# A change to a kernel

A Trainium2 kernel in Tile. Each change is traced through the code before it is run; then its result is given, and at the end why.

## The inputs

From the reference program:

~~~python
D_MODEL = 1024
BATCH = 1
SEQ = 512
DEPTH = 2
N_META = 16
POOL_WIDTH = D_MODEL // 2
POOL_WINDOWS = (2, 4, 8, 16)
POOL_GROUPS = len(POOL_WINDOWS)
POOL_GROUP_DIM = POOL_WIDTH // POOL_GROUPS
N_HEADS = 8
QK_NOPE_DIM = 64
QK_ROPE_DIM = 32
QK_HEAD_DIM = QK_NOPE_DIM + QK_ROPE_DIM
V_HEAD_DIM = 64
MLA_WIDTH = N_HEADS * V_HEAD_DIM
KV_LORA_RANK = 256
Q_LORA_RANK = 768
ROPE_THETA = 10000.0
NORM_EPS = 1e-6
Q_BLOCK = 128
MASK_VALUE = -1e30
IN_SPLITS = (POOL_WIDTH, POOL_WIDTH, Q_LORA_RANK, KV_LORA_RANK, QK_ROPE_DIM, MLA_WIDTH, D_MODEL, D_MODEL)
D_IN = sum(IN_SPLITS)
IN_SPLIT_POINTS = tuple(int(v) for v in np.cumsum(IN_SPLITS)[:-1])
DEPTH_2 = 1
N_ATTN_HEADS = 8
SUB_HEAD_DIM = 64
V_HEAD_DIM_2 = 2 * SUB_HEAD_DIM
ATTN_WIDTH = N_ATTN_HEADS * V_HEAD_DIM_2
LAMBDA_BASE = 0.8
LAMBDA_AMP = 0.6
LAMBDA_RATE = 0.3
LRU_WIDTH = 1024
LRU_BLOCKS = 8
LRU_BLOCK_DIM = LRU_WIDTH // LRU_BLOCKS
CONV_WIDTH = 4
CONV_PAD_LEFT = (CONV_WIDTH - 1) // 2
LRU_C = 8.0
def setup_inputs(seed=0):
    out = dict(first_inputs(seed))
    for name, value in second_inputs(seed + 1).items():
        if name != "x":
            out[name + "_2"] = value
    return out
def setup_inputs(seed=0):
    import zlib
    import numpy as np
    out = dict(_drawn_inputs(seed))
    spreads = {}
    factors = {'norm_gain': 3.384,
     'pool_scale': 7.432,
     'q_a_norm_gain': 8.0,
     'kv_a_norm_gain': 8.0,
     'q_norm_gain': 8.0,
     'k_norm_gain': 8.0,
     'b_gates_2': 47.126,
     'q_norm_gain_2': 24.272,
     'k_norm_gain_2': 12.934,
     'attn_subln_gain_2': 109.695,
     'lru_ba_2': 200.0,
     'lru_bi_2': 200.0,
     'norm2_gain_2': 9.779,
     'b_group_router_2': 34.634,
     'b_expert_router_2': 44.8,
     'norm1_gain_2': 3.254,
     'lambda_q1_2': 6.163,
     'lambda_k1_2': 5.797,
     'lambda_k2_2': 5.626,
     'conv_w_2': 27.728,
     'conv_b_2': 64.0,
     'lru_wa_2': 45.512,
     'lru_wi_2': 43.408,
     'lru_lambda_2': 41.824,
     'w_lru_o_2': 8.0}
    for name, (base, spread) in spreads.items():
        noise = np.random.default_rng([zlib.crc32(name.encode()), seed]).standard_normal(out[name].shape)
        drawn = base * np.exp(spread * noise) if base else spread * noise
        out[name] = __import__('jax').numpy.asarray(drawn.astype(out[name].dtype))
    for name, factor in factors.items():
        out[name] = (out[name] * factor).astype(out[name].dtype)
    return out
~~~

## The kernel

This version passes the check below. Parts that the changes do not touch are left out, as marked.

~~~python
import math
from contextlib import ExitStack, nullcontext
from functools import partial
from itertools import chain
import numpy as np
import concourse.bass as bass
import concourse.tile as tile
from concourse import mybir
F32 = mybir.dt.float32
F32R = mybir.dt.float32r
BF16 = mybir.dt.bfloat16
I32 = mybir.dt.int32
# ... lines 13 to 16 left out
P = 128
D = 1024
KD = D // P
SEQ = 512
META = 16
T = META + SEQ
DEPTH = 2
EPS = 1e-6
POOL_WINDOWS = (2, 4, 8, 16)
HEADS = 8
# ... lines 27 to 35 left out
NT = len(TOK)
FULL = [(0, T // 2), (T // 2, T // 2)]
REAL = [(META, SEQ)]
Q_TILES = [(True, 0), (False, 0), (False, 2), (True, 4), (False, 4), (False, 6)]
# ... lines 40 to 48 left out
class Weights:
# ... lines 50 to 62 left out
    def get(self, i):
        if i in self.split:
            return self.split.pop(i)
# ... lines 66 to 71 left out
class Later:
    def __init__(self, kb, name, n, width=T, dt=F32):
# ... lines 74 to 84 left out
class SquareSums:
    def __init__(self, kb, acc, o, toks, kt):
        self.kb, self.acc, self.o, self.toks, self.kt = kb, acc, o, toks, kt
        self.sum = kb.pair("sum", F32)[:, 0] if toks is TOK2 else kb.med.tile([P, T], F32, name="z", bufs=4)
        self.live = {0: self.sum}
    def tile(self, k):
        if k not in self.live:
            self.live[k] = self.kb.med.tile([P, T], F32, name="sq")
        return self.live[k]
    def done(self, k, off):
        sq = self.live.pop(k)
        self.off = off
        if k:
            self.kb.nc.gpsimd.tensor_tensor(self.sum[:, off:], self.sum[:, off:], sq[:, off:], op=ALU.add)
    def finish(self, acc=None):
        sq = self.sum[:, self.off:] if self.toks is TOK2 else self.sum
        if acc is not None:
            self.acc, self.kb.fresh = acc, True
        self.kb.col_sums(self.acc, self.o, sq, self.toks)
class Builder:
    def __init__(self, tc, A):
        self.tc, self.nc, self.A = tc, tc.nc, A
    def split(self, pool, src, F, th, tl, cap, urgent=True, hpool=None):
        nc = self.nc
        lo = nc.vector
        H = (hpool or pool).tile([P, cap], F32R, name=th)
        L = pool.tile([P, cap], F32R, name=tl)
        with self.tc.high_priority() if urgent else nullcontext():
            nc.scalar.copy(H[:, :F], src)
            lo.tensor_tensor(L[:, :F], src, H[:, :F].bitcast(F32), op=ALU.subtract)
# ... lines 115 to 139 left out
    def pool(self, name, bufs, space=None, side=None):
        kw = {}
        if space is not None:
            kw["space"] = space
        if side is not None:
            kw["side"] = side
        return self.tc.tile_pool(name=name, bufs=bufs, reuse_waits="tile", **kw)
    def pair(self, name, dt, shape=(P, 2, T)):
        return self.big.tile(list(shape), dt, name=f"{name}{self.uid()}", tag="A")
    def tiles(self, name, n, dt=F32):
        out = []
        for i in range(0, n, 2):
            t = self.pair(name, dt)
            out += [t[:, 0], t[:, 1]]
        return out[:n]
    def uid(self):
        self.n = getattr(self, "n", 0) + 1
        return self.n
    def banks(self, stack, name, *counts):
        return [stack.enter_context(self.pool(f"{name}{i}", n, bass.MemoryType.PSUM)) for i, n in enumerate(counts)]
    def psum(self):
        return self.ps.tile([P, 512], F32, name="mm")
    def fm_steps(self, w, kt, mts, xH, xL, cols, evac):
        per = max(1, 1024 // (kt * P))
        cur = None
        for m in range(mts):
            if m % per == 0:
                cur = w.get(m // per)
            wH, wL = [t.rearrange("p (m k c) -> p m k c", m=per, k=kt)[:, m % per] for t in cur]
            for c0, n in cols:
                ps = self.psum()
                for k in range(kt):
                    self.mm3(ps[:, :n], wH[:, k], wL[:, k], xH[k][:, c0:c0 + n], xL[k][:, c0:c0 + n],
                             k == 0, k == kt - 1)
                evac(m, ps[:, :n], c0, n)
            yield
    def fm(self, *a):
        for _ in self.fm_steps(*a):
            pass
    def bcast_cols(self, cols, tiles, out, name):
        nc = self.nc
        o = 0
        for lo in range(0, len(tiles), 4):
            grp = tiles[lo:lo + 4]
            ps = self.psum()
            q = 0
            for j, n in grp:
                nc.tensor.matmul(ps[:, q:q + n], cols[:n, j:j + 1].to_broadcast([n, P]), self.ident[:n, :n],
                                 start=True, stop=True)
                q += n
            nc.vector.tensor_copy(out[:, o:o + q], ps[:, :q])
            o += q
    def const(self):
        nc, cp, G = self.nc, self.cp, self.nc.gpsimd
        self.ident = cp.tile([P, P], F32, name="ident")
        self.ones = cp.tile([P, 2], F32, name="ones")
        jp = cp.tile([P, P], F32, name="jp")
# ... lines 197 to 210 stand in the diff
        self.ident_b = cp.tile([P, P], BF16, name="ident_b")
        G.tensor_copy(self.ident_b, self.ident)
        self.mask_b = cp.tile([P, P], BF16, name="mask_b")
        G.tensor_scalar(self.mask_b, jp, 0.0, NEG, op0=ALU.is_lt, op1=ALU.mult)
        self.mask_m = cp.tile([META, META], F32, name="mask_m")
        G.tensor_scalar(self.mask_m, jp[:META, :META], 0.0, NEG, op0=ALU.is_gt, op1=ALU.mult)
        self.rcnt = cp.tile([P, 16], F32, name="rcnt")
        nc.gpsimd.iota(self.rcnt, pattern=[[1, 16]], base=1, channel_multiplier=0, allow_small_or_imprecise_dtypes=True)
        nc.vector.reciprocal(self.rcnt, self.rcnt)
    def rope1_tables(self):
        nc, cp, A = self.nc, self.cp, self.A
        buf = self.pair("trig", F32).rearrange("p a b -> p (a b)")
        o = [0]
        def take(n, dt=F32):
            t = buf[:, o[0]:o[0] + n]
            o[0] += n
            return t if dt == F32 else t.bitcast(dt)
        def grid():
            return take(NT * 16).rearrange("p (j c) -> p j c", j=NT)
        pi = take(4, I32)
        nc.sync.dma_start(pi, A["positions"])
        pos = take(NT)
        nc.gpsimd.iota(pos[:, 0:1], pattern=[[0, 1]], base=0, channel_multiplier=1,
                       allow_small_or_imprecise_dtypes=True)
        nc.vector.tensor_copy(pos[:, 1:], pi)
        nc.vector.tensor_scalar(pos[:, 1:], pos[:, 1:], float(META), None, op0=ALU.add)
        inv = take(16)
        nc.sync.dma_start(inv, A["inv_freq"].partition_broadcast(P))
        ang, turns, r, ra, sin, cos = [grid() for _ in range(6)]
        for j in range(NT):
            nc.vector.tensor_scalar(ang[:, j], inv, pos[:, j:j + 1], None, op0=ALU.mult)
        magic = 1.5 * 2.0 ** 23
        nc.vector.tensor_scalar(turns, ang, 1.0 / (2 * math.pi), magic, op0=ALU.mult, op1=ALU.add)
        nc.vector.tensor_scalar(turns, turns, -magic, None, op0=ALU.add)
        rest = 2 * math.pi
        src = ang
        for i in range(4):
            if i < 3:
                e = math.floor(math.log2(rest)) - 9
                part = math.floor(rest / 2.0 ** e) * 2.0 ** e
            else:
                part = float(np.float32(rest))
            rest -= part
            nc.vector.scalar_tensor_tensor(r, turns, -part, src, op0=ALU.mult, op1=ALU.add)
            src = r
        lim = 3.1415925
        nc.vector.tensor_scalar(r, r, lim, -lim, op0=ALU.min, op1=ALU.max)
        nc.scalar.activation(sin, r, AF.Sin)
        nc.vector.tensor_scalar(ra, r, -1.0, None, op0=ALU.mult)
        nc.vector.tensor_tensor(ra, ra, r, op=ALU.min)
        nc.vector.tensor_scalar(ra, ra, math.pi / 2, None, op0=ALU.add)
        nc.scalar.activation(cos, ra, AF.Sin)
        self.TC, self.TS = {}, {}
        for l in range(DEPTH):
            g = self.sm.tile([P, ROPE], F32, name="g_k")
            nc.sync.dma_start(g, A["k_norm_gain"][l, 0, NOPE:].partition_broadcast(P))
            C = self.sm.tile([P, NT, ROPE], F32, name=f"TC{l}")
# ... lines 268 to 283 left out
        self.TQ = [self.sm.tile([P, T], F32, name=f"TQ{f}") for f in range(2)]
        def rows():
            for f in range(2):
                for j, (t0, n) in enumerate(TOK):
# ... lines 288 to 291 left out
    def prologue(self, gain, tiles, off, toks, tag):
        nc = self.nc
        V, S = nc.vector, nc.scalar
# ... lines 295 to 298 left out
        def split(k, x):
            S.activation(xH[k], x[:, off:], AF.Copy, scale=gain[:, k:k + 1])
            V.scalar_tensor_tensor(xL[k], x[:, off:], gain[:, k:k + 1], xH[k].bitcast(F32), op0=ALU.mult, op1=ALU.subtract)
# ... lines 302 to 305 left out
    def col_sums(self, acc, o, sq, toks):
        for j in sorted((j for j in range(len(toks)) if toks[j][1]), key=lambda j: -toks[j][1]):
            t0, n = toks[j]
            self.nc.tensor.matmul(acc[:n, o + j:o + j + 1], sq[:, t0:t0 + n], self.ones[:, 0:1],
                                  start=self.fresh, stop=True, skip_group_check=True)
            self.fresh = False
    def layer(self, l, pro, squares, w_ckv):
        nc, A, tc = self.nc, self.A, self.tc
        V, S, E = nc.vector, nc.scalar, nc.tensor
        big, med, sm = self.big, self.med, self.sm
        q_cols = FULL if l == 0 else REAL
        q0 = 0 if l == 0 else META
        q_tok = list(range(NT)) if l == 0 else list(range(1, NT))
        wi = {k: Weights(self, A["w_" + k][l], 1024, 2) for k in W1 if k not in ("k_rope", "c_kv")}
        xH, xL, acc, _, ssx = pro
        gqa = self.col("gqa", A["q_a_norm_gain"][l], KQ)
        gkva = self.col("gkva", A["kv_a_norm_gain"][l], KKV)
        psc = self.col("psc", A["pool_scale"][l], 4)
        gk = self.col("gk96", A["k_gain"][l], 1)
        gq = self.col("gq96", A["q_gain"][l], 1)
        V.tensor_tensor(gk, gk, gq, op=ALU.mult)
        def sums(o):
            sums_of[o].finish()
            s = sm.tile([P, NT], F32, name=f"cols{o}")
            V.memset(s[:, 0:1], 1.0)
            if o < 10 or l == 0:
                V.tensor_copy(s[:META, 0:1], acc[:META, o:o + 1])
            V.tensor_copy(s[:, 1:NT], acc[:, o + 1:o + NT])
            return s
        sums_of = {0: ssx}
        def ev_lat(dst, gain, o, kt, toks):
            ss = SquareSums(self, acc, o, toks, kt)
            sums_of[o] = ss
            def ev(m, ps, c0, n):
                sl = slice(c0, c0 + n)
                S.activation(ss.tile(m)[:, sl], ps, AF.Square)
                S.activation(dst[0][m][:, sl], ps, AF.Copy, scale=gain[:, m:m + 1])
                V.scalar_tensor_tensor(dst[1][m][:, sl], ps, gain[:, m:m + 1], dst[0][m][:, sl].bitcast(F32),
                                       op0=ALU.mult, op1=ALU.subtract)
                if c0 + n == T:
                    ss.done(m, 0 if toks[0][1] else META)
            return ev
        ckvH, ckvL = self.tiles("ckvH", KKV, F32R), self.tiles("ckvL", KKV, F32R)
        self.fm(w_ckv, KD, KKV, xH, xL, FULL, ev_lat((ckvH, ckvL), gkva, 5, KKV, TOK))
        for square in squares:
            square()
        cqH, cqL = self.tiles("cqH", KQ, F32R), self.tiles("cqL", KQ, F32R)
        qtoks = TOK if l == 0 else [(0, 0)] + TOK[1:]
        if l == 0:
            rope_rows = self.rope1_tables()
        steps = self.fm_steps(wi["c_q"], KD, KQ, xH, xL, q_cols, ev_lat((cqH, cqL), gqa, 10, KQ, qtoks))
        for _ in range(3):
            next(steps)
        sx = sums(0)
        vx = sm.tile([P, NT], F32, name="vx")
        V.tensor_scalar(vx, sx, 1.0 / D, EPS, op0=ALU.mult, op1=ALU.add)
        inv = sm.tile([P, NT], F32, name="inv")
        self.rsqrt(inv, vx, [P, NT], sm)
        epsx = sm.tile([P, NT], F32, name="epsx")
        V.tensor_scalar(epsx, vx, EPS, None, op0=ALU.mult)
        skv = sums(5)
        r2kv = sm.tile([P, NT], F32, name="r2kv")
        V.scalar_tensor_tensor(skv, skv, 1.0 / 256, epsx, op0=ALU.mult, op1=ALU.add)
        self.rsqrt(r2kv, skv, [P, NT], sm)
        for _ in steps:
# ... lines 371 to 379 stand in the diff
        w.load(0)
        src = w.raw[0][:, :KD * ROPE].rearrange("p (k c) -> p k c", k=KD)
        wkr = self.wp.tile([P, KD, 2, ROPE], F32R, name="wkr", tag="wh")
        S.copy(wkr[:, :, 0], src)
        V.tensor_tensor(wkr[:, :, 1], src, wkr[:, :, 0].bitcast(F32), op=ALU.subtract)
        wkr = wkr.rearrange("p k h c -> p k (h c)")
        kr = med.tile([2 * ROPE, T], F32, name="sq")
        for c0, n in FULL:
            ps = self.psum()
            for k in range(KD):
                for i, x in enumerate((xH, xL)):
                    E.matmul(ps[:2 * ROPE, :n], wkr[:, k], x[k][:, c0:c0 + n], start=k == i == 0,
                             stop=k == KD - 1 and i == 1)
            S.copy(kr[:, c0:c0 + n], ps[:2 * ROPE, :n])
        kpe = sm.tile([P, NT, ROPE], F32, name="kpe")
        V.memset(kpe[:, 0], 0.0)
        ps = self.psum()
        for j, (t0, n) in enumerate(TOK):
            E.matmul(ps[:n, j * ROPE:(j + 1) * ROPE], kr[:, t0:t0 + n], self.fold, start=True, stop=True)
        V.tensor_scalar(kpe[:META, 0], ps[:META, :ROPE], inv[:META, 0:1], None, op0=ALU.mult)
        V.tensor_tensor(kpe[:, 1:], ps[:, ROPE:NT * ROPE].rearrange("p (j c) -> p j c", c=ROPE),
                        inv[:, 1:, None].to_broadcast([P, NT - 1, ROPE]), op=ALU.mult)
        rot = sm.tile([P, NT, ROPE], F32, name="rot")
        tmp = sm.tile([P, NT, ROPE], F32, name="ropetmp")
        TCk, TSk = self.TC[l], self.TS[l]
        V.tensor_tensor(rot, kpe, TCk, op=ALU.mult)
        V.tensor_tensor(tmp[:, :, :16], kpe[:, :, 16:], TSk[:, :, :16], op=ALU.mult)
        V.tensor_tensor(tmp[:, :, 16:], kpe[:, :, :16], TSk[:, :, 16:], op=ALU.mult)
        V.tensor_tensor(rot, rot, tmp, op=ALU.add)
        tor = tmp
        nc.gpsimd.tensor_copy(tor[:, :, :16], rot[:, :, 16:])
        nc.gpsimd.tensor_copy(tor[:, :, 16:], rot[:, :, :16])
# ... lines 412 to 417 stand in the diff
            t = self.pair("vt", F32, (P, 2, SEQ))
            vt += [t[:, 0], t[:, 1]]
        wkv = Weights(self, A["w_kv_b"][l], 1024, 2)
        sk = sm.tile([P, NT, HEADS], F32, name="sk")
        V.memset(sk[:, 0], 1.0)
        for hf in range(2):
            wH, wL = [t.rearrange("p (k c) -> p k c", k=KKV) for t in wkv.get(hf)]
            hs = slice(4 * hf, 4 * hf + 4)
            for j, (t0, n) in enumerate(TOK):
                ps = self.psum()
                for k in range(KKV):
                    self.mm3(ps[:n], ckvH[k][:, t0:t0 + n], ckvL[k][:, t0:t0 + n], wH[:, k], wL[:, k],
                             k == 0, k == KKV - 1)
                p4 = ps[:n].rearrange("p (h c) -> p h c", h=4)
                S.activation(km[j][:n, hs, :NOPE], p4[:, :, :NOPE], AF.Copy, scale=r2kv[:n, j:j + 1])
                V.tensor_scalar(vt[j][:n, hf * 256:(hf + 1) * 256].rearrange("p (h c) -> p h c", h=4),
                                p4[:, :, NOPE:], r2kv[:n, j:j + 1], None, op0=ALU.mult)
                sqk = med.tile([P, 4, NOPE], F32, name="sqk", tag="pr")
                S.activation(sqk[:n], km[j][:n, hs, :NOPE], AF.Square)
                V.tensor_reduce(sk[:n, j, hs], sqk[:n], axis=AX.X, op=ALU.add)
        V.tensor_tensor(sk, sk, skr[:, :, None].to_broadcast([P, NT, HEADS]), op=ALU.add)
        V.tensor_scalar(sk, sk, 1.0 / QK, EPS, op0=ALU.mult, op1=ALU.add)
        r3k = sm.tile([P, NT, HEADS], F32, name="r3k")
        self.rsqrt(r3k, sk, [P, NT, HEADS], sm)
        for j, (t0, n) in enumerate(TOK):
            r3 = r3k[:n, j, :, None]
            V.tensor_tensor(km[j][:n, :, :NOPE], km[j][:n, :, :NOPE], r3.to_broadcast([n, HEADS, NOPE]), op=ALU.mult)
            for c, t in ((NOPE, rot), (QK, tor)):
                V.tensor_tensor(km[j][:n, :, c:c + ROPE], t[:n, j, None, :].to_broadcast([n, HEADS, ROPE]),
                                r3.to_broadcast([n, HEADS, ROPE]), op=ALU.mult)
        qT = [self.pair("qT", F32, (P, 2, T)) for _ in range(4)]
        live = {}
# ... lines 450 to 456 stand in the diff
                for i in range(4):
                    h = h0 + i
                    rows = slice(i * ROPE, (i + 1) * ROPE)
                    for f, r in enumerate((NOPE, QK)):
                        V.tensor_tensor(qT[h // 2][r:r + ROPE, h % 2, sl], ps[rows], self.TQ[f][rows, sl], op=ALU.mult)
            else:
# ... lines 463 to 481 stand in the diff
        def k_steps():
            for j in [*range(1, NT), 0]:
                t0, n = TOK[j]
                for h0 in (0, 4):
                    ps = self.psum()
                    for i in range(4):
                        E.transpose(ps[:, i * n:(i + 1) * n], km[j][:n, h0 + i, :], self.ident[:n, :n])
                    for i in (0, 2):
                        dst = kT[(h0 + i) // 2][:, :, t0:t0 + n]
                        src = ps[:, i * n:(i + 2) * n].rearrange("p (h t) -> p h t", h=2)
                        if i:
                            V.tensor_scalar(dst, src, gk, None, op0=ALU.mult)
                        else:
                            S.activation(dst, src, AF.Copy, scale=gk)
                yield
        u = self.tiles("u", 4)
        def ev_u(m, ps, c0, n):
            V.tensor_tensor(u[m][:, c0:c0 + n], ps, inv_b[:, c0:c0 + n], op=ALU.mult)
        def ev_silu2(dst):
            def ev(m, ps, c0, n):
                z = dst[m][:, c0:c0 + n]
                th = med.tile([P, T], F32, name="z", bufs=4)
                V.tensor_tensor(z, ps, inv_b[:, c0:c0 + n], op=ALU.mult)
                S.activation(th[:, :n], z, AF.Tanh, scale=0.5)
                V.scalar_tensor_tensor(z, th[:, :n], 1.0, z, op0=ALU.add, op1=ALU.mult)
            return ev
        szm = self.tiles("szm", 4)
        z_steps = self.fm_steps(wi["z_mla"], KD, 4, xH, xL, q_cols, ev_silu2(szm))
# ... lines 510 to 522 stand in the diff
            E.transpose(ps[:n, j * HEADS:(j + 1) * HEADS], qss[:, t0:t0 + n], self.ident[:HEADS, :HEADS])
        if l == 0:
            V.tensor_copy(sb[:META, 0], ps[:META, :HEADS])
        V.tensor_copy(sb[:, 1:], ps[:, HEADS:NT * HEADS].rearrange("p (j h) -> p j h", h=HEADS))
        r3q = sm.tile([P, NT, HEADS], F32, name="r3q")
        V.scalar_tensor_tensor(sb, sb, 1.0 / QK, eq[:, :, None].to_broadcast([P, NT, HEADS]), op0=ALU.mult, op1=ALU.add)
        self.rsqrt(r3q, sb, [P, NT, HEADS], sm)
        V.tensor_scalar(r3q, r3q, SCALE1, None, op0=ALU.mult)
        for _ in zip(z_steps, k_steps):
            pass
        def fillers():
            yield from self.fm_steps(wi["u_pool"], KD, 4, xH, xL, FULL, ev_u)
            zs = self.tiles("zs", 4)
            yield from self.fm_steps(wi["z_pool"], KD, 4, xH, xL, q_cols, ev_silu2(zs))
            G = nc.gpsimd
            def zt(dt=F32):
                return med.tile([P, T], dt, name="z", bufs=4)
            pp = self.pair("means", F32)
            def mix(g):
                w = POOL_WINDOWS[g]
                s, d, i = u[g], 1, 0
                while d < w:
                    s2 = pp[:, i]
                    i = 1 - i
                    G.tensor_copy(s2[:, :d], s[:, :d])
                    G.tensor_tensor(s2[:, d:], s[:, d:], s[:, :T - d], op=ALU.add)
                    s, d = s2, 2 * d
                x = pp[:, i]
                G.tensor_scalar(x[:, q0:], s[:, q0:], 1.0 / w, None, op0=ALU.mult)
                if l == 0:
                    G.tensor_tensor(x[:, :w - 1], s[:, :w - 1], self.rcnt[:, :w - 1], op=ALU.mult)
                G.tensor_tensor(u[g][:, q0:], x[:, q0:], u[g][:, q0:], op=ALU.subtract)
            def ev_gmla(m, ps, c0, n):
                sl = slice(c0, c0 + n)
                z = zt()
                V.tensor_tensor(z[:, :n], ps, inv_b[:, sl], op=ALU.mult)
                S.activation(gm[m][:, sl], z[:, :n], AF.Tanh, scale=0.5)
            for g in range(4):
                mix(g)
            gates = self.fm_steps(wi["g_mla"], KD, KD, xH, xL, q_cols, ev_gmla)
            wgH, wgL = Weights(self, A["pool_w_group"][l], 512, 1).get(0)
            wgH = wgH.rearrange("p (g c) -> p g c", g=4)
            wgL = wgL.rearrange("p (g c) -> p g c", g=4)
            for g in range(4):
                next(gates)
                yield
                mH, mL = zt(F32R), zt(F32R)
                S.copy(mH[:, q0:], u[g][:, q0:])
                V.tensor_tensor(mL[:, q0:], u[g][:, q0:], mH[:, q0:].bitcast(F32), op=ALU.subtract)
                next(gates)
                yield
                for c0, n in q_cols:
                    sl = slice(c0, c0 + n)
                    ps = self.psum()
                    self.mm3(ps[:, :n], wgH[:, g], wgL[:, g], mH[:, sl], mL[:, sl], True, True)
                    yp = zt()
                    V.scalar_tensor_tensor(yp[:, :n], ps[:, :n], psc[:, g:g + 1], zs[g][:, sl], op0=ALU.mult, op1=ALU.mult)
                    S.activation(ypH[g][:, sl], yp[:, :n], AF.Copy, scale=0.5)
                    V.scalar_tensor_tensor(ypL[g][:, sl], yp[:, :n], 0.5, ypH[g][:, sl].bitcast(F32),
                                           op0=ALU.mult, op1=ALU.subtract)
            def ev_copy(m, ps, c0, n):
                S.copy(part[m][:, c0:c0 + n], ps)
            yield from self.fm_steps(Weights(self, A["pool_w_up"][l], 1024, 2), 4, KD, [ypH[g] for g in range(4)],
                                     [ypL[g] for g in range(4)], q_cols, ev_copy)
            def ev_gpool(m, ps, c0, n):
                sl = slice(c0, c0 + n)
                z = zt()
                V.tensor_tensor(z[:, :n], ps, inv_b[:, sl], op=ALU.mult)
                S.activation(z[:, :n], z[:, :n], AF.Tanh, scale=0.5)
                V.scalar_tensor_tensor(part[m][:, sl], z[:, :n], 1.0, part[m][:, sl], op0=ALU.add, op1=ALU.mult)
            yield from self.fm_steps(wi["g_pool"], KD, KD, xH, xL, q_cols, ev_gpool)
        part, gm, og = Later(self, "part", KD), Later(self, "gm", KD), []
        ypH, ypL = Later(self, "ypH", 4, T, F32R), Later(self, "ypL", 4, T, F32R)
        fill = fillers()
        for step, _ in enumerate(self.attention1(l, qT, kT, vt, r3q, szm, og), 1):
            for _ in range(1 if step % 4 == 2 else 2):
                next(fill, None)
        for _ in fill:
            pass
        mgH, mgL = self.tiles("mgH", KD, F32R), self.tiles("mgL", KD, F32R)
        def ev_merge(m, ps, c0, n):
            sl = slice(c0, c0 + n)
            z = med.tile([P, T], F32, name="z", bufs=4)
# ... lines 606 to 608 left out
            V.scalar_tensor_tensor(mgL[m][:, sl], z[:, :n], 0.5, mgH[m][:, sl].bitcast(F32),
                                   op0=ALU.mult, op1=ALU.subtract)
# ... lines 611 to 613 left out
    def attention1(self, l, qT, kT, vt, r3q, szm, og):
        nc = self.nc
        V, S, E = nc.vector, nc.scalar, nc.tensor
        med, sm = self.med, self.sm
        om = []
        def meta():
            n = META
            ps = self.ps_tr.tile([P, 512], F32, name="tr")
            for h in range(HEADS):
                E.matmul(ps[:n, h * n:(h + 1) * n], qT[h // 2][:, h % 2, :n], kT[h // 2][:, h % 2, :n], start=True, stop=True)
            s = sm.tile([n, HEADS, n], F32, name="ms")
            V.tensor_tensor(s, ps[:n, :HEADS * n].rearrange("p (h c) -> p h c", h=HEADS),
                            r3q[:n, 0, :, None].to_broadcast([n, HEADS, n]), op=ALU.mult)
            V.tensor_tensor(s, s, self.mask_m[:, None, :].to_broadcast([n, HEADS, n]), op=ALU.add)
            mx = sm.tile([n, HEADS], F32, name="mmx")
            V.tensor_reduce(mx, s, axis=AX.X, op=ALU.max)
            V.tensor_tensor(s, s, mx[:, :, None].to_broadcast([n, HEADS, n]), op=ALU.subtract)
# ... lines 631 to 633 left out
            V.tensor_tensor(s, s, mx[:, :, None].to_broadcast([n, HEADS, n]), op=ALU.mult)
            pt = self.ps_tr.tile([P, 512], F32, name="tr")
            for h in range(HEADS):
                E.transpose(pt[:n, h * n:(h + 1) * n], s[:, h, :], self.ident[:n, :n])
            sT = sm.tile([n, HEADS * n], F32, name="msT")
            S.copy(sT, pt[:n, :HEADS * n])
            op = self.ps_tr.tile([P, 512], F32, name="tr")
            for h in range(HEADS):
                c = (h // 2) * n
                r = VD * (h % 2)
                E.matmul(op[r:r + VD, c:c + n], vt[0][:n, h * VD:(h + 1) * VD], sT[:, h * n:(h + 1) * n],
                         start=True, stop=True)
            o = sm.tile([P, HEADS // 2 * n], F32, name="om")
            S.copy(o, op[:, :HEADS // 2 * n])
# ... lines 648 to 653 left out
        for hp in range(HEADS // 2):
            po = self.ps_pv.tile([P, 512], F32, name="pv")
            for i in range(1, NT):
# ... lines 657 to 660 left out
                parts = list(zip(cuts, cuts[1:]))
                pr = med.tile([P, T, 2], F32, name="pr")
# ... lines 663 to 666 left out
                for e in range(2):
                    c = r3q[:, i, 2 * hp + e:2 * hp + e + 1]
                    scs = []
                    for q, (a, b) in enumerate(parts):
                        sc = self.ps_sc.tile([P, 512], F32, name="sc")
                        scs.append(sc[:, :b - a])
                        E.matmul(sc[:, :b - a], qT[hp][:, e, t0:t0 + n], kT[hp][:, e, a:b], start=True, stop=b < nk)
                        if b == nk:
                            E.matmul(sc[:, t0 - a:nk - a], self.mask_b, self.ident_b, start=False, stop=True)
# ... lines 676 to 679 left out
                    for q, (a, b) in enumerate(parts):
# ... lines 681 to 688 left out
                E.transpose(ptm[:2 * META, :n], pr[:, :META].rearrange("p k e -> p (k e)"), self.ident)
# ... lines 690 to 693 left out
                for lo in range(0, len(blocks), 4):
                    grp = blocks[lo:lo + 4]
                    pt = self.ps_tr.tile([P, 512], F32, name="tr")
                    for q, (e, b) in enumerate(grp):
                        E.transpose(pt[:, q * P:(q + 1) * P], pr[:, META + b * P:META + (b + 1) * P, e], self.ident)
                    pT = med.tile([P, 512], F32, name="pT", bufs=3)
                    cp = S.copy if lo == 0 else V.tensor_copy
                    cp(pT[:, :len(grp) * P], pt[:, :len(grp) * P])
                    for q, (e, b) in enumerate(grp):
                        pts[e, b] = pT[:, q * P:(q + 1) * P]
                pi = po[:, (i - 1) * P:i * P]
                E.matmul(pi, pm, vm[:, hp], start=True, stop=False, skip_group_check=True)
                for e in range(2):
# ... lines 707 to 709 left out
                    for b in range(nb):
                        E.matmul(dst, pts[e, b], vt[1 + b][:, hc], start=False, stop=b == nb - 1,
# ... lines 712 to 715 left out
                E.transpose(pi, ok.rearrange("p e c -> p (e c)"), self.ident)
# ... lines 717 to 724 left out
            self.gate_og(dst, po, szm[hp], slice(META, T))
            yield
    def gate_og(self, dst, o, sz, sl):
# ... lines 728 to 732 left out
        nc.vector.scalar_tensor_tensor(dst[:, 1, sl], g[:, :n], 0.5, dst[:, 0, sl].bitcast(F32),
                                       op0=ALU.mult, op1=ALU.subtract)
    def wout(self, w, mgH, mgL, cols, res, spill, add):
        nc = self.nc
        live = {}
        def ev(m, ps, c0, n):
            sl = slice(c0, c0 + n)
            if m not in live:
                live[m] = self.med.tile([P, 2, T], F32, name="xr", tag="pr")
                nc.sync.dma_start(live[m][:, 0, cols[0][0]:], res[m][:, cols[0][0]:])
            r, x = live[m][:, 0], live[m][:, 1]
            nc.vector.tensor_tensor(x[:, sl], ps, r[:, sl], op=ALU.add)
            if c0 + n == T:
# ... lines 746 to 749 left out
    def block1(self):
        nc, tc, A = self.nc, self.tc, self.A
        with ExitStack() as ctx:
# ... lines 753 to 770 left out
            for k in range(KD):
                split(k, x[k])
                if k >= 4:
                    early.pop(0)()
            while len(early) > 2:
                early.pop(0)()
# ... lines 777 to 797 left out
    def block2(self, xH, xL, squares, out):
        nc, A, tc = self.nc, self.A, self.tc
        V, S, E = nc.vector, nc.scalar, nc.tensor
        with ExitStack() as ctx:
# ... lines 802 to 812 left out
            epsx = sm.tile([P, 4], F32, name="epsx2")
# ... lines 814 to 857 left out
            next(steps)
            acc = self.ps_pv.tile([P, SEQ], F32, name="pv")
            squares.finish(acc)
            V.tensor_scalar(vx, acc[:, :4], 1.0 / D, EPS, op0=ALU.mult, op1=ALU.add)
            self.rsqrt(inv, vx, [P, 4], sm)
            next(steps)
            self.bcast_cols(inv, [(j, P) for j in range(4)], inv_b, "inv2")
            V.tensor_scalar(epsx, vx, EPS, None, op0=ALU.mult)
# ... lines 866 to 868 left out
            for _ in steps:
                pass
# ... lines 871 to 873 left out
            def ev_gelu2(m, ps, c0, n):
# ... lines 875 to 883 left out
                V.scalar_tensor_tensor(lL[m], z, 0.5, lH[m].bitcast(F32), op0=ALU.mult, op1=ALU.subtract)
            qkv = [{}, {}]
            gelu = self.fm_steps(wi["lru_g"], KD, 8, xH, xL, C0, ev_gelu2)
            fill = chain(self.qkv2(0, wi, xH, xL, inv, epsx, qkv[0]), gelu)
            wl = Weights(self, A["w2_lru"], 1024, 1)
            for grp in range(4):
                wH, wL = [t.rearrange("p (n m c) -> p n m c", n=2, m=4) for t in wl.get(grp)]
                units = []
                for nn in range(2):
                    n = 2 * grp + nn
                    rH = med.tile([P, SEQ], F32R, name="rH", tag="hl")
                    rL = med.tile([P, SEQ], F32R, name="rL", tag="hl")
                    ix = med.tile([P, 2, SEQ], F32, name="ix", tag="pr")
                    a, m2 = self.pair("la", F32, (P, 2, SEQ)), self.pair("lm", F32, (P, 2, SEQ))
                    S.copy(rH, xr[n])
                    V.tensor_tensor(rL, xr[n], rH.bitcast(F32), op=ALU.subtract)
                    for dd in range(2):
                        u = 8 * dd + n
                        if dd == 0:
                            pr, pi = [self.ps_sc.tile([P, SEQ], F32, name="sc") for _ in range(2)]
# ... lines 904 to 927 left out
                for _ in range(5 if grp < 2 else 4):
                    next(fill, None)
# ... lines 930 to 932 left out
            def ev_lru_o(m, ps, c0, n):
                S.copy(part[m], ps)
# ... lines 935 to 947 left out
            fill = chain(gelu,
                         self.fm_steps(Weights(self, A["w_lru_o_2"], 1024, 2), KD, 8, lH, lL, C0, ev_lru_o),
                         self.qkv2(1, wi, xH, xL, inv, epsx, qkv[1]))
            for step, _ in enumerate(self.attention2(0, qkv[0], ld, gs, o)):
                for _ in range(2 if step >= 2 else 0):
                    next(fill, None)
            for _ in fill:
                pass
# ... lines 956 to 959 left out
            for step, _ in enumerate(self.attention2(1, qkv[1], ld, gs, o)):
                if step >= 0:
                    next(fill, None)
            for _ in fill:
                pass
        self.route = self.keep.enter_context(self.pool("route", 1))
        with ExitStack() as ctx:
# ... lines 967 to 979 left out
            def ev_merge(m, ps, c0, n):
# ... lines 981 to 984 left out
                V.scalar_tensor_tensor(mL[m], z, 0.5, mH[m].bitcast(F32), op0=ALU.mult, op1=ALU.subtract)
# ... lines 986 to 1002 left out
            def rows(m, xo):
                sl = slice(m * P, m * P + P)
                pt = self.ps_tr.tile([P, 512], F32, name="tr")
                for j, (t0, w) in enumerate(TOK2):
                    E.transpose(pt[:, j * P:(j + 1) * P], xo[:, t0:t0 + w], self.ident)
                xr = med.tile([P, 4, P], F32, name="xrow")
                hr = med.tile([P, 4, P], F32, name="hr")
                S.copy(xr, pt.rearrange("p (j c) -> p j c", j=4))
# ... lines 1011 to 1013 left out
            def ev_out(m, ps, c0, n):
# ... lines 1015 to 1018 left out
                sq = ssum if m == 0 else med.tile([P, SEQ], F32, name="sq3", tag="z", bufs=3)
                S.activation(sq, xo, AF.Square)
                if 0 < m < KD - 1:
                    nc.gpsimd.tensor_tensor(ssum, ssum, sq, op=ALU.add)
                def square_sums(src):
                    for j, (t0, w) in enumerate(TOK2):
                        E.matmul(acc[:, 80 + j:81 + j], src[:, t0:t0 + w], self.ones[:, 0:1], start=False,
                                 stop=src is sq, skip_group_check=True)
                def logits():
                    for j, (t0, w) in enumerate(TOK2):
                        E.matmul(acc[:, 20 * j:20 * j + 20], xo[:, t0:t0 + w], wr[:, m], start=m == 0 and j == 0,
# ... lines 1030 to 1033 left out
                if m:
                    held.pop()()
# ... lines 1036 to 1038 left out
                else:
                    square_sums(ssum)
                    logits()
                    square_sums(sq)
# ... lines 1043 to 1048 left out
    def lambda2(self):
# ... lines 1050 to 1058 left out
        nc.vector.tensor_tensor(neg, s[:, 1:2], s[:, 0:1], op=ALU.subtract)
# ... lines 1060 to 1076 left out
    def qkv2(self, b, wi, xH, xL, inv, epsx, out):
        nc = self.nc
        V, S = nc.vector, nc.scalar
        sm, med = self.sm, self.med
        if b == 0:
            self.rope2_tables()
        for w in ("k", "q", "v"):
# ... lines 1084 to 1088 left out
            pss = [self.psum() for _ in range(4)]
# ... lines 1090 to 1100 left out
            for j in range(4):
# ... lines 1102 to 1105 left out
                sq = med.tile([P, SEQ], F32, name="sq_", tag="th")
# ... lines 1107 to 1109 left out
                S.activation(sq, ps, AF.Square)
                V.tensor_reduce(ss[:, j], sq.rearrange("p (s c) -> p s c", s=8), axis=AX.X, op=ALU.add)
# ... lines 1112 to 1121 left out
            V.scalar_tensor_tensor(ss, ss, 1.0 / 64, epsx[:, :, None].to_broadcast([P, 4, 8]), op0=ALU.mult, op1=ALU.add)
# ... lines 1123 to 1131 left out
    def attention2(self, b, qkv, lneg, gs, out):
        nc = self.nc
        V, S, E = nc.vector, nc.scalar, nc.tensor
        sm, med = self.sm, self.med
        qt, kt, vt, rq = qkv["q"], qkv["k"], qkv["v"], qkv["f"]
        halves = (slice(0, 64), slice(64, P)), (slice(64, P), slice(0, 64))
        for hh in range(4):
            h = 4 * b + hh
            KH = self.pair("kh2", F32R, (P, 2, SEQ))
            KL = med.tile([P, SEQ], F32R, name="kl2", tag="hl")
            QS = self.pair("q2", F32R, (P, 2, SEQ))
            for src, t2 in ((kt, KH), (qt, QS)):
                pt = self.ps_tr.tile([P, SEQ], F32, name="tr")
                for j in range(4):
                    E.transpose(pt[:, j * P:(j + 1) * P], src[j][:, hh * P:(hh + 1) * P], self.ident)
                for c, (own, other) in enumerate(halves):
                    S.copy(t2[own, c], pt[own])
                    low = KL[own] if t2 is KH else t2[other, c]
                    V.tensor_tensor(low, pt[own], t2[own, c].bitcast(F32), op=ALU.subtract)
# ... lines 1151 to 1155 left out
            for i in range(4):
# ... lines 1157 to 1162 left out
                cc = rq[:, i, 2 * hh:2 * hh + 2]
                for c, (own, _) in enumerate(halves):
                    c1 = slice(c, c + 1)
                    sc = self.ps_sc.tile([P, SEQ], F32, name="sc")
                    E.matmul(sc, QS[:, c, ts], KH[:, c], start=True, stop=False)
                    E.matmul(sc, QS[own, c, ts], KL[own], start=False, stop=True)
# ... lines 1169 to 1175 left out
                for j in range(4):
                    E.transpose(pt[:, j * P:(j + 1) * P], pr[:, 0, j * P:(j + 1) * P], self.ident)
                pT = med.tile([P, SEQ], F32, name="pT", bufs=2)
                S.copy(pT, pt)
                for j in range(4):
                    E.matmul(po[:, i], pT[:, j * P:(j + 1) * P], vt[j][:, hh * P:(hh + 1) * P], start=j == 0, stop=j == 3)
# ... lines 1182 to 1186 left out
            V.tensor_scalar(so, so, 1.0 / P, EPS, op0=ALU.mult, op1=ALU.add)
            self.rsqrt(so, so, [P, 4], sm)
            V.tensor_tensor(ot, ot, so[:, :, None].to_broadcast([P, 4, P]), op=ALU.mult)
            for j in range(4):
                E.transpose(po[:, j], ot[:, j], self.ident)
# ... lines 1192 to 1194 left out
            V.scalar_tensor_tensor(t2[:, 1], po, gs, t2[:, 0].bitcast(F32), op0=ALU.mult, op1=ALU.subtract)
            yield
    def expert_weights(self, i, pool=None, queue=None):
        if pool is None:
            w = self.big.tile([P, 2 * T], F32, name=f"we{self.uid()}", tag="A")
# ... lines 1200 to 1203 left out
    def routing_constants(self):
        nc, A, sm = self.nc, self.A, self.route
        V, G = nc.vector, nc.gpsimd
        kw = dict(allow_small_or_imprecise_dtypes=True)
        R = {}
        def tile(name, shape, dt=F32):
            R[name] = sm.tile(list(shape), dt, name=name)
            return R[name]
        nc.sync.dma_start(tile("br", [P, 20]), A["b_router"].partition_broadcast(P))
        G.iota(tile("iota", [P, P]), pattern=[[1, P]], base=1, channel_multiplier=0, **kw)
        V.tensor_copy(tile("iota_b", [P, P], BF16), R["iota"])
        V.memset(tile("eps", [P, 1]), EPS)
        jp = tile("before", [P, P])
        G.iota(jp, pattern=[[1, P]], base=0, channel_multiplier=-1, **kw)
        V.tensor_scalar(tile("upto_b", [P, P], BF16), jp, 0.0, None, op0=ALU.is_ge)
        V.memset(tile("allone_b", [P, P], BF16), 1.0)
        G.iota(tile("first", [P, 4]), pattern=[[-1, 4]], base=4, channel_multiplier=0, **kw)
        G.iota(tile("spare", [P, 1]), pattern=[[0, 1]], base=SEQ, channel_multiplier=1, **kw)
        t = tile("tok", [P, 4, 3])
        G.iota(t[:, :, 0], pattern=[[0, 4]], base=0, channel_multiplier=1, **kw)
        G.iota(t[:, :, 1], pattern=[[P, 4]], base=0, channel_multiplier=0, **kw)
# ... lines 1225 to 1227 left out
        G.iota(t[:, :, 0], pattern=[[-1, EG], [1, EG]], base=0, channel_multiplier=0, **kw)
        G.iota(t[:, :, 1], pattern=[[1, EG], [-1, EG]], base=0, channel_multiplier=0, **kw)
        V.tensor_scalar(t, t, 0.0, None, op0=ALU.is_gt)
        t = tile("tab", [P, NE, 20])
        G.iota(t[:, :, 4:], pattern=[[-1, NE], [1, NE]], base=0, channel_multiplier=0, **kw)
        V.tensor_scalar(t[:, :, 4:], t[:, :, 4:], 0.0, None, op0=ALU.is_equal)
        return R
    def routing(self, acc, R):
        nc, A = self.nc, self.A
        V, S, E = nc.vector, nc.scalar, nc.tensor
# ... lines 1238 to 1252 left out
        V.tensor_reduce(gmx, gl, axis=AX.X, op=ALU.max)
        V.tensor_tensor(goh, gl, b4(gmx), op=ALU.is_ge)
        V.tensor_tensor(goh, goh, R["first"][:, None, :].to_broadcast([P, 4, 4]), op=ALU.mult)
        V.tensor_reduce(top, goh, axis=AX.X, op=ALU.max)
        V.tensor_tensor(goh, goh, b4(top), op=ALU.is_equal)
# ... lines 1258 to 1262 left out
        for h, op in enumerate((ALU.is_gt, ALU.is_ge)):
# ... lines 1264 to 1274 left out
        V.tensor_scalar(chosen, place, 1.5, None, op0=ALU.is_lt)
        V.tensor_tensor(ec_b.rearrange("p j (g e) -> p j g e", g=NG), spread(chosen), gb, op=ALU.mult)
        ps = self.psum()
        E.matmul(ps[:, :4 * NE], R["upto_b"], ec_b.rearrange("p j e -> p (j e)"), start=True, stop=False,
                 skip_group_check=True)
        for j in range(4):
            E.matmul(ps[:, (j + 1) * NE:5 * NE], R["allone_b"], ec_b[:, j:j + 1].to_broadcast([P, 4 - j, NE]),
# ... lines 1282 to 1288 left out
        V.tensor_tensor(ge, gl, b4(gmx), op=ALU.subtract)
        S.activation(ge, ge, AF.Exp)
        V.tensor_reduce(gw, ge, axis=AX.X, op=ALU.add)
        m1, m2, o2 = sv("m1", 4), sv("m2", 4), sv("o2", 4, 4)
        V.tensor_reduce(m1, es, axis=AX.X, op=ALU.max)
        V.scalar_tensor_tensor(o2, place, 1.0, es, op0=ALU.is_equal, op1=ALU.mult)
        V.tensor_reduce(m2, o2, axis=AX.X, op=ALU.add)
        c1, c2 = sv("c1", 4), sv("c2", 4)
        V.tensor_tensor(c2, m2, m1, op=ALU.subtract)
        S.activation(c2, c2, AF.Exp)
        V.tensor_scalar(c1, c2, 1.0, None, op0=ALU.add)
        V.tensor_tensor(c1, c1, gw, op=ALU.mult)
        V.reciprocal(c1, c1)
        V.tensor_tensor(c1, c1, inv, op=ALU.mult)
        V.tensor_tensor(c2, c2, c1, op=ALU.mult)
        fac, w1 = sv("fac", 4, HX), sv("w1", 4, EG)
        V.tensor_copy(fac[:, :, 0], inv)
        V.scalar_tensor_tensor(w1, place, 0.0, b4(c1), op0=ALU.is_equal, op1=ALU.mult)
        V.scalar_tensor_tensor(o2, place, 1.0, b4(c2), op0=ALU.is_equal, op1=ALU.mult)
        V.tensor_tensor(w1, w1, o2, op=ALU.add)
# ... lines 1309 to 1311 left out
        for q in range(3):
            part = R["tok_b"][:, :, 3 + q * HX:3 + (q + 1) * HX]
            V.tensor_copy(part, fac)
            if q < 2:
                V.tensor_tensor(fac, fac, part, op=ALU.subtract)
# ... lines 1317 to 1323 left out
    def slots(self, rank, n, name, pool, now=True):
        V, E, R = self.nc.vector, self.nc.tensor, self.R
# ... lines 1326 to 1332 left out
        def products(j, a, b):
            for e in range(n):
                E.matmul(pd[:, W * e + a:W * e + b], ohs[j][:, e], R["tok_b"][:, j, a:b],
# ... lines 1336 to 1358 left out
    def moe(self, out):
        nc, A, tc = self.nc, self.A, self.tc
        V, S, E, G = nc.vector, nc.scalar, nc.tensor, nc.gpsimd
        with ExitStack() as ctx:
# ... lines 1363 to 1368 left out
            def gather(s):
                xe = med.tile([P, D], F32, name="xe", bufs=2)
                G.indirect_dma_start(out=xe, out_offset=None, in_=self.hbuf,
                                     in_offset=bass.IndirectOffsetOnAxis(ap=s[0], axis=0))
                return xe
            def feature_major(xe):
                eH = med.tile([P, KD, P], F32R, name="eH")
                eL = med.tile([P, KD, P], F32R, name="eL")
                for q in range(2):
                    pt = self.ps_tr.tile([P, 512], F32, name="tr")
                    for k in range(4):
                        E.transpose(pt[:, k * P:(k + 1) * P], xe[:, (4 * q + k) * P:(4 * q + k + 1) * P], self.ident)
                    p4 = pt.rearrange("p (k c) -> p k c", k=4)
                    ks = slice(4 * q, 4 * q + 4)
                    S.copy(eH[:, ks], p4)
                    V.tensor_tensor(eL[:, ks], p4, eH[:, ks].bitcast(F32), op=ALU.subtract)
# ... lines 1385 to 1399 left out
            def hidden(hd, pu, last=False):
                V.tensor_tensor(hd, hd, pu, op=ALU.mult)
                pt = self.ps_tr.tile([P, 512], F32, name="tr")
                for k in range(4):
                    E.transpose(pt[:, k * P:(k + 1) * P], hd[:, k * P:(k + 1) * P], self.ident)
# ... lines 1405 to 1407 left out
                S.copy(hH, p4)
                V.tensor_tensor(hL, p4, hH.bitcast(F32), op=ALU.subtract)
                return hH, hL
            def down(s, h, weights, cw, between=None, last=False):
# ... lines 1412 to 1425 left out
                G.indirect_dma_start(out=out, out_offset=bass.IndirectOffsetOnAxis(ap=s[1], axis=0),
# ... lines 1427 to 1432 left out
            def static_weights(e):
                def get(i):
                    at = uses.index((e, i))
                    for e1, i1 in uses[len(parts):at + 1 + 1]:
                        w = self.ahead.pop((e1, i1), None)
# ... lines 1438 to 1471 left out
            with tc.If(most > P):
                nc.sync.dma_start(self.tab, self.R["tab"].rearrange("p e c -> p (e c)"))
                with tc.For_i(0, NE, 1) as e:
                    d = med.tile([P, 20], F32, name="d")
                    nc.sync.dma_start(d, self.tab[:, bass.ds(e * 20, 20)])
                    def loop_weights(i):
                        w = self.big.tile([P, 2 * T], F32, name="wl_", tag="A")
# ... lines 1479 to 1493 left out
    def build(self, out):
        nc, tc = self.nc, self.tc
        with ExitStack() as ctx, ExitStack() as late:
            en = ctx.enter_context
            self.keep = ctx
            self.cp = en(self.pool("cp", 1))
# ... lines 1500 to 1503 left out
            self.xs = [dr.tile([KD, P, T], F32, name=f"xs{i}") for i in range(DEPTH)]
# ... lines 1505 to 1529 left out
Q_COLS = np.concatenate([np.arange(h * QK + NOPE, h * QK + QK) if rope else np.arange(h * QK, h * QK + NOPE)
                         for rope, h0 in Q_TILES for h in range(h0, h0 + (4 if rope else 2))])
# ... lines 1532 to 1539 left out
def layout(i):
    A = {}
    A["xT"] = np.ascontiguousarray(np.concatenate([i["meta_tokens"], i["x"][0]], 0).T.reshape(KD, P, T))
    A["positions"] = np.ascontiguousarray(i["positions"].reshape(SEQ // P, P).T)
# ... lines 1544 to 1597 left out
~~~

## The check

Each version is built for the chip and then run in the instruction-level simulator with its race detector on. The run must end, and the outputs must be finite and agree with the reference within bounds. A version can fail by a data race, a semaphore race, a deadlock, NaN or inf, wrong values, a read of memory that it has not written, or a refusal by the build. The simulator fills memory that was never written with NaN and refuses most reads of bytes that still belong to an earlier tile. Tile gives a tile its slot at its first write; tiles of one tag take their slots in the order in which the code first writes them, while other ready work may be reordered; a deadlock over slots is found when the kernel is built. The race detector takes semaphore waits and drains, with what follows from them, as order. Queue order serves between TensorE's matmuls and transposes, except in the row-tile case below; on another engine it does not order a compute instruction's write after an earlier compute instruction's read, whatever the distance. It also counts as data races, when nothing orders them, two engines on one PSUM bank and 32-partition quadrant, reads included; two matmuls from different row tiles of one tiling mode into one bank and quadrant; and two Pool instructions in which different Q7 cores both read or both write the same 16 partitions, the cores being counted from each operand's start partition. A wait on an engine's compute instruction covers its earlier compute instructions. Most reads of SBUF or PSUM bytes last written under another tensor's name are refused, padding included.

## Change 1, to the kernel above

~~~diff
--- before.py
+++ after.py
@@ -197,14 +197,14 @@
         nc.gpsimd.iota(jp, pattern=[[1, P]], base=0, channel_multiplier=-1, allow_small_or_imprecise_dtypes=True)
         G.tensor_scalar(self.ident, jp, 0.0, None, op0=ALU.is_equal)
         nc.vector.memset(self.ones, 1.0)
-        self.heads = cp.tile([P, len(Q_TILES), HEADS], F32R, name="heads")
-        hh, lo = [cp.tile([P, len(Q_TILES), HEADS], F32, name=n) for n in ("hh", "hl")]
+        self.heads = cp.tile([P, len(Q_TILES), HEADS], F32, name="heads")
+        hh, lo = self.heads, cp.tile([P, len(Q_TILES), HEADS], F32, name="hl")
         for m, (rope, h) in enumerate(Q_TILES):
             G.iota(hh[:, m], pattern=[[NOPE, HEADS]], base=-NOPE * h, channel_multiplier=-2 if rope else -1,
                    allow_small_or_imprecise_dtypes=True)
         G.tensor_scalar(lo, hh, float(-NOPE), None, op0=ALU.is_gt)
         G.tensor_scalar(hh, hh, 0.0, None, op0=ALU.is_le)
-        G.tensor_tensor(self.heads, hh, lo, op=ALU.mult)
+        G.tensor_tensor(hh, hh, lo, op=ALU.mult)
         self.fold = cp.tile([2 * ROPE, ROPE], F32, name="fold")
         for p in (0, ROPE):
             G.tensor_copy(self.fold[p:p + ROPE], self.ident[p:p + ROPE, p:p + ROPE])
@@ -371,9 +371,6 @@
             pass
         if l == 0:
             rope_rows()
-        eq = sums(10)
-        V.scalar_tensor_tensor(eq, eq, 1.0 / 768, epsx, op0=ALU.mult, op1=ALU.add)
-        V.tensor_scalar(eq, eq, EPS, None, op0=ALU.mult)
         inv_b = med.tile([P, T], F32, name="inv_b", bufs=1)
         self.bcast_cols(inv, [(j, TOK[j][1]) for j in range(NT)], inv_b, "inv")
         w = Weights(self, A["w_k_rope"][l], 256, 1)
@@ -412,6 +409,9 @@
         V.tensor_tensor(kpe, kpe, kpe, op=ALU.mult)
         skr = sm.tile([P, NT], F32, name="skr")
         V.tensor_reduce(skr, kpe, axis=AX.X, op=ALU.add)
+        eq = sums(10)
+        V.scalar_tensor_tensor(eq, eq, 1.0 / 768, epsx, op0=ALU.mult, op1=ALU.add)
+        V.tensor_scalar(eq, eq, EPS, None, op0=ALU.mult)
         km = [self.pair("km", F32, (P, HEADS, P)) for _ in range(NT)]
         vt = []
         for j in range(0, NT, 2):
@@ -450,7 +450,7 @@
         def ev_q(m, ps, c0, n):
             sl = slice(c0, c0 + n)
             if m not in live:
-                live[m] = med.tile([P, T], F32, name="sq")
+                live[m] = med.tile([P, T], F32, name="z", bufs=4)
             S.activation(live[m][:, sl], ps, AF.Square)
             rope, h0 = Q_TILES[m]
             if rope:
@@ -463,19 +463,12 @@
                 for e in range(2):
                     S.copy(qT[h0 // 2][:NOPE, e, sl], ps[e * NOPE:(e + 1) * NOPE])
             if c0 + n == T:
-                sq = live.pop(m)[:, q0:]
-                hl = [med.tile([P, T], F32R, name="z", bufs=4)[:, q0:] for w in "HL"]
-                S.copy(hl[0], sq)
-                nc.gpsimd.tensor_tensor(hl[1], sq, hl[0].bitcast(F32), op=ALU.subtract)
                 if m:
                     q_sums(m - 1)
-                live["hl", m] = hl
         def q_sums(m):
-            hl = live.pop(("hl", m))
+            sq = live.pop(m)
             for c, (a, w) in enumerate(q_cols):
-                for i, t in enumerate(hl):
-                    E.matmul(qs[c][:HEADS, :w], self.heads[:, m], t[:, a - q0:a - q0 + w],
-                             start=m == 0 and i == 0, stop=m == len(Q_TILES) - 1 and i == 1)
+                E.matmul(qs[c][:HEADS, :w], self.heads[:, m], sq[:, a:a + w], start=m == 0, stop=m == len(Q_TILES) - 1)
         qs = [self.ps_sc.tile([P, 512], F32, name="sc") for _ in q_cols]
         self.fm(Weights(self, A["w_q_b"][l], 768, 2), KQ, len(Q_TILES), cqH, cqL, q_cols, ev_q)
         kT = [self.pair("kT", F32, (P, 2, T)) for _ in range(4)]
@@ -510,13 +503,14 @@
         k_steps = k_steps()
         next(k_steps)
         next(z_steps)
+        q_sums(len(Q_TILES) - 1)
         next(k_steps)
-        q_sums(len(Q_TILES) - 1)
         sb = sm.tile([P, NT, HEADS], F32, name="sb")
         V.memset(sb[:, 0], 1.0)
         qss = med.tile([HEADS, T], F32, name="sq")
         for c, (a, m) in enumerate(q_cols):
             S.copy(qss[:, a:a + m], qs[c][:HEADS, :m])
+        next(z_steps)
         ps = self.psum()
         for j in q_tok:
             t0, n = TOK[j]
~~~

### Trace

1. The diff, hunk by hunk.
 - const(): `self.heads` changes from F32R to F32. `hh` becomes the same tile, `lo` stays, and the product is written in place.
 - layer(), old place: `eq = sums(10)` and its two Vector ops leave the spot after `rope_rows()`.
 - layer(), new place: the same three lines stand after the `skr` reduction. They touch `acc` columns 10 to 14, the c_q square-sum tile (tag "z"), `cols10` and `epsx`.
 - ev_q: `live[m]` moves from tag "sq" to tag "z", bufs 4.
 - ev_q end and q_sums: the H/L split goes. One fp32 matmul per column group reads `sq[:, a:a + w]` into the `qs` banks.
 - After ev_q: `q_sums(len(Q_TILES) - 1)` moves before the second `next(k_steps)`, and a new `next(z_steps)` stands after the `qss` copies.

2. heads tile. `G.iota(hh[:, m], ...)` writes all six planes. `G.tensor_scalar(lo, hh, ...)` reads them before `G.tensor_scalar(hh, hh, 0.0, ...)` overwrites. Then `G.tensor_tensor(hh, hh, lo, op=ALU.mult)` follows. Does the alias lose the original numbers too early? No: `lo` is taken first, and the last op needs only the two masks. Input and output of each op share partitions and start at partition 0, so each Q7 core meets only its own 16 partitions. Tile's dependency tracking supplies the waits. The values are 0 or 1 as before.

3. sums(10) moved. `finish()` reads `self.sum`, a "z" tile first written during c_q. Could another tile of that tag need its slot before the new place? Between the two places stand `inv_b` (own tag), `kr` (tag "sq"), `wkr` (tag "wh") and psum "mm" tiles. No "z" tile is requested until ev_q, which runs after the new place. The addends of SquareSums were in tag "sq" and are consumed by `ss.done`, so `kr` gets its slot. `epsx` and `acc` get no newer namesake in the printed span, and `eq` is next used in the r3q computation, after the move. `self.fresh` is changed only by `finish(acc)` in block2 and by col_sums in the printed lines. The order 0, 5, 10 stays, so no later start flag clears the bank. For l = 1, column 0 comes from the memset.

4. ev_q in tag "z". At m = 0 one tile is live. At m = 1 a second is written, then `q_sums(0)` pops the first. At m = 5 tiles 4 and 5 are live and `q_sums(4)` pops 4. At most two are held of four. `next(z_steps)` then takes two `th` tiles for FULL or one for REAL, with tile 5 held: three. `q_sums(5)` follows and frees tile 5. No tile waits for a slot whose last reader stands later in a full set.

5. q_sums operands. Layer 0: q_cols = [(0, 264), (264, 264)], the Squares write 0:264 and 264:528, and the reads are the same. Layer 1: q_cols = [(16, 512)], written 16:528, read 16:528; columns 0:16 are not touched. Both matmul operands are fp32 in SBUF, the output is at most `[8, 512]` fp32, 2048 bytes, one bank. `start=m == 0` opens each bank once and `stop` falls on m = 5. With two different `sc` tiles, no start flag clears the other group's bits. The accumulated sum is complete before `S.copy(qss[...], qs[c][:HEADS, :m])`, because q_sums(5) is emitted before it.

6. The moved q_sums(5) stands between PE work on other banks. The Trainium skill's page on PSUM gives bits per bank and quadrant, so the k_steps transposes into "mm" banks leave the `qs` groups alone.

7. The extra `next(z_steps)`. Does the paired loop still drain both generators? `fm_steps(wi["z_mla"], KD, 4, ...)` yields four times, at m = 0 to 3. `k_steps` walks `[*range(1, NT), 0]`. NT is 5: `positions` gives four columns for tokens 1 to 4, plus the META tile, and T = 528. So it yields five times, in order j = 1, 2, 3, 4, 0.
 - Before: explicit calls take k twice and z once. `for _ in zip(z_steps, k_steps)` then has z with 3 left and k with 3 left. Three pairs run: k does j = 3, 4, 0. Both are done.
 - After: explicit calls take k twice (j = 1, 2) and z twice (m = 0, 1). The zip has z with 2 left and k with 3 left. Trip 1: z m = 2, k j = 3. Trip 2: z m = 3, k j = 4. Trip 3: `z_steps` is asked first and is exhausted, so zip ends without asking k.
 The body for j = 0 never runs.

8. What j = 0 would have written: `dst = kT[(h0 + i) // 2][:, :, t0:t0 + n]` with t0 = 0, n = 16, that is columns 0:16 of all four kT pairs. Does another line write them? The trips j = 1 to 4 write 16:528 only. `kT = [self.pair("kT", ...)]` makes the tiles without a fill. The name `k_steps` was rebound to the generator and is not advanced again in the printed tail of layer(); `fillers()` and the loop over `attention1` do not take it.

9. Who reads them? In `meta()`: `E.matmul(ps[:n, ...], qT[h // 2][:, h % 2, :n], kT[h // 2][:, h % 2, :n], ...)` with n = 16 reads exactly columns 0:16. The main loop has `kT[hp][:, e, a:b]`; the cuts are in lines left out, but `pr[:, :META]` is transposed, so scores for the meta keys are computed from those columns as well. This holds in both layers. The bytes in the slot of tag "A" are either untouched since power-up, or last written under another tile's name, since the ring has held many tiles by then. Either is a read without a writer.

10. Weighing. Steps 2 to 6 close: in-place mask, moved sums, slot counts and matmul groups. Step 7 is fixed by Python iteration and does not depend on the schedule: the meta-token key transposes are never emitted. Any NaN would only follow from that read. The forecast is that the run stops at the attention score matmul reading columns 0:16 of kT, which nothing has written under that name.

Verdict before the run: it reads memory that it has not written, or goes out of bounds (chance of passing: 3 in 100).

### Result

The version read memory that it had not written, or went out of bounds.

~~~text
RuntimeError: Attempt to read data for sbuf tensor kT36_1443 (id: 164) accessed memory that's potentially conflicting with
  - trigq22_368 (line 148, 
~~~

## Trying a fix

Steps 7 to 9 found this fault. `kT36_1443` is a tile from `self.pair("kT", ...)`, read in columns 0:16, which the missing j = 0 trip should write. Line 148 belongs to the older tile `trigq22_368`, made in `pair`; the message is cut there. A repair can finish `k_steps` after `zip` stops.

~~~diff
--- before.py
+++ after.py
@@ -524,4 +524,6 @@
         V.tensor_scalar(r3q, r3q, SCALE1, None, op0=ALU.mult)
         for _ in zip(z_steps, k_steps):
+            pass
+        for _ in k_steps:
             pass
         def fillers():
~~~

After two paired trips `zip` finds `z_steps` exhausted and leaves `k_steps` untouched with one body to go. The added loop runs j = 0, which fills columns 0:16 of all four kT pairs before `attention1` reads them. It takes only "mm" tiles, each evacuated at once, and no new SBUF tile. The remaining risk is a slot or accuracy fault behind the first one; the slot counts and single fp32 matmuls of the trace make that small. Chance of passing: 88 in 100.

The patched version passed the check.

The run confirms that the trip j = 0 and its writes were the missing part; the patched version was not run on a chip. The patch cures the fault and keeps the whole change, adding no wait by hand. Because the change takes one z step earlier, the last key trip has no z step emitted beside it. A `next(k_steps)` next to the new `next(z_steps)` would be another place, not tried.

## Why change 1 failed

The case turns on Python's zip order: zip asks its first argument first and stops when that one is exhausted, without asking the second. This follows from the code; the refusal of bytes last written under another tensor's name comes from the check. Before the change both generators had three yields left, so equal counts protected the last key trip. A chip would be harmed too, though not run: no instruction writes those key columns, so stale bytes would enter the meta-token scores.

The trace in hindsight. The forecast was right, by the true cause. Step 7 decided it by counting the yields, and steps 8 and 9 found the missing writer and the reader. The result settles step 9's open choice between untouched bytes and another tile's bytes: they belonged to another tile. The pick in step 10 of an attention score matmul as the reader stays likely, since the message does not name it. Step 9's main-loop read partly rested on left-out cuts. The matmul in `meta()` is printed with its columns, but the call of `meta()` is in left-out lines. The pass of the patched version bears out steps 2 to 6 as far as the check goes: no second fault showed behind the first.

To carry over. When a change adds, removes or moves a `next()` on a generator that is later drained by `zip`, recount the yields left on each side and check which one zip asks first, since the longer one may lose its remaining trips and the writes in them.
